# A change to a kernel

A Trainium2 kernel in Tile for eight cores. Each change is traced through the code before it is run; then its result is given, and at the end why.

## The inputs

From the reference program:

~~~python
D_MODEL = 1024
BATCH = 1
SEQ = 256
DEPTH = 2
ATTN_HEAD_DIM = 64
ATTN_HEADS = D_MODEL // 256
ATTN_V_DIM = 2 * ATTN_HEAD_DIM
ATTN_QK_WIDTH = ATTN_HEADS * 2 * ATTN_HEAD_DIM
ATTN_V_WIDTH = ATTN_HEADS * ATTN_V_DIM
Q_BLOCK = 128
ROPE_THETA = 10000.0
SSM_GROUP_CH = 16
SSM_GROUPS = D_MODEL // 32
SSM_WIDTH = SSM_GROUPS * SSM_GROUP_CH
SSM_STATE = 64
SSM_DT_MIN = 1e-3
SSM_DT_MAX = 1e-1
N_BRANCHES = 2
OFF_K = ATTN_QK_WIDTH
OFF_V = OFF_K + ATTN_QK_WIDTH
OFF_U = OFF_V + ATTN_V_WIDTH
OFF_G = OFF_U + SSM_WIDTH
IN_WIDTH = OFF_G + N_BRANCHES * D_MODEL
D_FF = 256 * ((8 * D_MODEL // 3 + 255) // 256)
N_EXPERTS = 8
TOP_K = 2
MOE_BLOCK = 256
RMS_EPS = 1e-6
kernel_name = "hybrid_diffattn_s5_moe_encoder"
~~~

The reference program's inputs, by name, type and shape, before any split over the cores:

~~~text
x: bfloat16 [1, 256, 1024]
norm_mix: bfloat16 [2, 1024]
w_in: bfloat16 [2, 1024, 4096]
attn_lambda: bfloat16 [2, 4, 64]
attn_subln: bfloat16 [2, 128]
ssm_lam_re: bfloat16 [2, 2, 32, 64]
ssm_lam_im: bfloat16 [2, 2, 32, 64]
ssm_log_dt: bfloat16 [2, 2, 32]
ssm_b_re: bfloat16 [2, 2, 32, 64, 16]
ssm_b_im: bfloat16 [2, 2, 32, 64, 16]
ssm_c_re: bfloat16 [2, 2, 32, 16, 64]
ssm_c_im: bfloat16 [2, 2, 32, 16, 64]
ssm_d: bfloat16 [2, 512]
w_glu: bfloat16 [2, 512, 512]
w_branch: bfloat16 [2, 2, 512, 1024]
w_out: bfloat16 [2, 1024, 1024]
norm_ffn: bfloat16 [2, 1024]
ffn_w1: bfloat16 [1, 1024, 2816]
ffn_w3: bfloat16 [1, 1024, 2816]
ffn_w2: bfloat16 [1, 2816, 1024]
moe_router: bfloat16 [1, 1024, 8]
moe_w1: bfloat16 [1, 8, 1024, 2816]
moe_w3: bfloat16 [1, 8, 1024, 2816]
moe_w2: bfloat16 [1, 8, 2816, 1024]
norm_final: bfloat16 [1024]
~~~

## The kernel

This version passes the check below. Parts that the changes do not touch are left out, as marked.

~~~python
import math
from collections import deque
from contextlib import ExitStack
import numpy as np
import ml_dtypes
import concourse.bass as bass
import concourse.tile as tile
from concourse import mybir
BF = mybir.dt.bfloat16
F32 = mybir.dt.float32
ALU = mybir.AluOpType
ACTF = mybir.ActivationFunctionType
AX = mybir.AxisListType
NK = 73
TWO_PI = 6.283185
MAGIC = 12582912.0
EPS = 1e-6
def input_shard_spec():
    ab = ("core_a", "core_b", "hbm")
    return {
        "x": (None, ab, None),
        "ssm_lam_re": (None, None, ab, None),
# ... lines 23 to 38 left out
def _consts():
# ... lines 40 to 43 left out
    mult = np.zeros((4, NK), np.float32)
    for d in range(2):
        for pair in range(2):
            c = d * 2 + pair
            mult[c, 0:4] = [0, 1, 2, 3] if d == 0 else [3, 2, 1, 0]
            mult[c, 4:8] = [1, 2, 3, 4] if d == 0 else [4, 3, 2, 1]
            mult[c, 8] = 1
            mult[c, 9:73] = 4 * np.arange(64)
    mult = np.broadcast_to(mult.reshape(-1), (128, 4 * NK))
# ... lines 53 to 65 left out
    cb = np.concatenate([ident, tri, ones], axis=1).astype(ml_dtypes.bfloat16)
    return cf, rope, cb
def kernel(tc, ins, outs):
    nc = tc.nc
    V, A, G, S, P = nc.vector, nc.scalar, nc.gpsimd, nc.sync, nc.tensor
# ... lines 71 to 74 left out
    RG = [list(range(8))]
    W0, W1, W2, W3 = 3, 5, 7, 8
    with ExitStack() as st:
        st.enter_context(tc.manual_schedule())
        cst = st.enter_context(tc.sbuf_pool(name="cst", bufs=1))
        big = st.enter_context(tc.sbuf_pool(name="big", bufs=1))
        ovl = st.enter_context(tc.sbuf_pool(name="ovl", bufs=1))
        wk = st.enter_context(tc.sbuf_pool(name="wk", bufs=1))
        exb = st.enter_context(tc.sbuf_pool(name="exb", bufs=1))
        ps = st.enter_context(tc.psum_pool(name="ps", bufs=5))
        pd = st.enter_context(tc.psum_pool(name="pd", bufs=1))
        pq = st.enter_context(tc.psum_pool(name="pq", bufs=2))
        def mmps(shape, dt=F32, name="mm"):
            return ps.tile(shape, dt, name=name, tag="mm")
        xb = wk.tile([128, 256], BF, name="xb")
        S.dma_start(out=xb[:], in_=ins["x"].rearrange("o j (fq f) -> (o j fq) f", fq=4))
        cf = cst.tile([128, cf_np.shape[1]], F32, name="cf")
        cb = cst.tile([128, 384], BF, name="cb")
        A.preload_act_table(ACTF.Exp)
        onesf = wk.tile([128, 128], F32, name="onesf")
        V.memset(onesf[:], 1.0)
        neghalf = cst.tile([128, 1], F32, name="neghalf")
        V.memset(neghalf[:], -0.5)
        wd = cst.tile([128, 512], BF, name="wd")
# ... lines 99 to 104 left out
        econ = cst.tile([128, 1], F32, name="econ")
        G.memset(econ[:], math.e)
        def gain(src, name, eng=S):
            t = cst.tile([128, 256], BF, name=name)
            ap = src.rearrange("(fq f) -> fq f", fq=4)
            apb = bass.AP(ap.tensor, ap.offset, [[0, 32], [256, 4], [1, 256]])
            return t, (lambda: eng.dma_start(out=t[:], in_=apb))
        g_mix, g_ffn = [None, None], [None, None]
        g_mix[0], ld_ = gain(ins["norm_mix"][0], "gmix0", S)
        ld_()
        dm = pd.tile([128, 512], F32, name="dm")
        def warm(n_):
            for i_ in range(n_):
                P.matmul(dm[:], wd[:, 0:128], wd[:], start=True, stop=True)
        def smps(shape, dt=F32, name="sm"):
            return pq.tile(shape, dt, name=name, tag="sm")
        raw = []
        def load_raw(l, go, go2):
            pr = wk.tile([8, 128], BF, name=f"pr{l}")
            ld = wk.tile([4, 2], BF, name=f"ld{l}")
            dd = wk.tile([2, 32], BF, name=f"dd{l}")
            bt = wk.tile([128, 2, 4, 16], BF, name=f"bt{l}")
            ct = wk.tile([64, 2, 128], BF, name=f"ct{l}")
# ... lines 128 to 141 left out
        lamt = [cst.tile([128, 4, 64], BF, name=f"lamt{l}") for l in range(2)]
        subln = cst.tile([128, 2], BF, name="subln")
        raw_late = []
        load_raw(0, lambda f, **k: f(**k), lambda f, **k: raw_late.append((f, k)))
        xn_r = [exb.tile([128, 8, 256], BF, name=f"xn_r{i}") for i in range(2)]
        rs_r = [exb.tile([128, 8, 256], BF, name=f"rs_r{i}") for i in range(2)]
        a_r = [exb.tile([128, 8, 128], BF, name="a_r")] * 2
        s_r = [exb.tile([128, 4, 256], BF, name="s_r")] * 2
        h_r = xn_r[1][:].rearrange("p a f -> p (a f)")
        g_r = exb.tile([128, 2], F32, name="g_r")
        o_r = xn_r[0]
        souts = [t[:] for t in (*xn_r, *rs_r, a_r[0], s_r[0], g_r)]
        xn_r = [xn_r[0], xn_r[1], xn_r[0]]
        rs_r = rs_r * 2
        cc = st.enter_context(tc.collective(replica_groups=RG, shared_outs=souts, sems=14))
        sems = list(cc.sems)
        def exchange(dst, src, dst_tile, **pat):
            sem = sems.pop(0)
            inc = cc.remote_dma_broadcast_einops(dst, src, remote_sem=sem, **pat)
            return lambda: cc.wait_inc(sem, inc, acquire=[dst_tile[:]])
        pid = S.partition_id()
        head = pid // 2
        half = pid % 2
        SYNC = mybir.DependencyInfo(mybir.DependencyClass.Sync, mybir.DependencyReason.DATA)
        pending = deque()
        def release(n, marker):
            for _ in range(n):
                if pending:
                    d = pending.popleft()()
                    tc.add_manual_dep(d.ins, marker.ins.name, SYNC, reason="load window")
        def defer(fn, *a, **k):
            pending.append(lambda: fn(*a, **k))
        NC1, NC2 = 256, 256 + 4 * NK + 128
        xcur = wk.tile([128, 256], F32, name="x0", tag="xcur", bufs=2)
        blk = cf[:, 0:128]
        mult = cf[:, NC1:NC1 + 4 * NK].rearrange("p (c k) -> p c k", c=4)
# ... lines 178 to 180 left out
        rk = cst.tile([128, 2, 128], F32, name="ropek")
        rq = cst.tile([128, 128], F32, name="ropeq")
        def load_win(l, go):
            w = ovl.tile([128, 8, 704], BF, name=f"win{l}", offset=0)
# ... lines 185 to 195 left out
            go[5](S.dma_start, out=w[:, :, 576:704], in_=src[:, :, bass.ds(3072 + pid * 128, 128)])
            return w
        def now(f, **k):
            f(**k)
        def u_now(f, **k):
            f(**k)
        def k_now(f, **k):
            f(**k)
            for f_, k_ in raw_late[:8]:
                f_(**k_)
            for f_, k_ in raw_late[8:]:
                raw_defer.append((f_, k_))
        raw_defer = []
        win = [load_win(0, [u_now, k_now, defer, defer, defer, defer]), None]
        def load_mix(l, go):
            def T(shape, name, o):
                return ovl.tile(shape, BF, name=f"{name}{l}", offset=11264 + o)
            wg = T([128, 4, 512], "wg", 0)
            wb0 = T([128, 4, 128], "wb0", 4096)
            wb1 = T([128, 4, 128], "wb1", 5120)
            wo = T([128, 1024], "wo", 6144)
            go(S.dma_start, out=wg[:], in_=ins["w_glu"][l].rearrange("(p k) n -> p k n", k=4))
            go(S.dma_start, out=wb1[:], in_=ins["w_branch"][l, 1].rearrange("(p k) n -> p k n", k=4))
            go(S.dma_start, out=wb0[:], in_=ins["w_branch"][l, 0].rearrange("(h e) n -> e h n", e=128))
            go(S.dma_start, out=wo[:], in_=ins["w_out"][l])
            return wg, wb0, wb1, wo
        for f_, k_ in raw_defer:
            defer(f_, **k_)
        mixw = [load_mix(0, defer), None]
        wr = cst.tile([128, 8, 8], F32, name="wr")
        wrb = wk.tile([128, 8, 8], BF, name="wrb")
        f1 = ovl.tile([128, 8, 352], BF, name="f1", offset=19456)
        f3 = ovl.tile([128, 8, 352], BF, name="f3", offset=19456 + 5632)
        f2 = ovl.tile([128, 3, 1024], BF, name="f2", offset=19456 + 11264)
        load_raw(1, defer, defer)
        for i, (nm, l) in enumerate((("norm_ffn", 0), ("norm_mix", 1))):
            t_, ld_ = gain(ins[nm][l], f"g{nm}{l}")
            (g_ffn if i == 0 else g_mix)[l] = t_
            pending.append(ld_)
        defer(S.dma_start, out=f1[:], in_=ins["ffn_w1"][0].rearrange("(k p) f -> p k f", p=128))
        defer(S.dma_start, out=f3[:], in_=ins["ffn_w3"][0].rearrange("(k p) f -> p k f", p=128))
        defer(S.dma_start, out=f2[:, 0:2], in_=ins["ffn_w2"][0, 0:256].rearrange("(k p) d -> p k d", p=128))
        defer(S.dma_start, out=f2[0:96, 2], in_=ins["ffn_w2"][0, 256:352])
        defer(S.dma_start, out=cf[:, NC2:], in_=cf_d[:, NC2:])
        defer(S.dma_start, out=cb[:, 128:384], in_=cb_d[:, 128:384])
        defer(S.dma_start, out=wrb[:], in_=ins["moe_router"][0].rearrange("(k p) e -> p k e", p=128))
        g_ffn[1], ld_ = gain(ins["norm_ffn"][1], "gffn1")
        pending.append(ld_)
        g_fin, ld_ = gain(ins["norm_final"], "gfin")
        pending.append(ld_)
        WINDOWS = dict(mixA0=25, mixB0=5, rs0=4, ag1=13, rs1=3, mixA1=6, mixB1=3, rs2=2)
        def insert(at, fn):
            tail = [pending.popleft() for _ in range(at)]
            rest = list(pending)
            pending.clear()
            pending.extend(tail)
            r = fn()
            pending.extend(rest)
            return r
        m1 = big.tile([128, 11, 8, 256], BF, name="m1", offset=0)
        m3a = big.tile([128, 5, 8, 256], BF, name="m3a", offset=45056)
        m3b = None
        mview = [ins[nm][0, 0].rearrange("(k p) (j c) -> j p k c", p=128, c=256) for nm in ("moe_w1", "moe_w3")]
        def load_m(i, j):
            t = m1[:, j] if i == 0 else (m3a[:, j] if j < 5 else m3b[:, j - 5])
            return S.dma_start(out=t, in_=mview[i][j])
        for j in range(11):
            defer(load_m, 0, j)
            defer(load_m, 1, j)
        def rstd_of(ssum_ps, n, name):
            ms = wk.tile([128, 1], F32, name="ms" + name, tag="ms", bufs=2)
            V.tensor_scalar(out=ms[:], in0=ssum_ps, scalar1=1.0 / n, scalar2=EPS, op0=ALU.mult, op1=ALU.add)
            r = wk.tile([128, 1], F32, name="rs" + name, tag="rstd", bufs=2)
            G.tensor_tensor(out=r[:], in0=ms[:], in1=neghalf[:], op=ALU.pow)
            return r
        def norm_rstd(x, name, hook=lambda i: None, w0=W0, w1=W1):
            sq = wk.tile([128, 256], F32, name="sq" + name, tag="sq", bufs=1)
            ss = wk.tile([128, 1], F32, name="ss" + name, tag="ss", bufs=2)
            A.activation(out=sq[:], in_=x[:], func=ACTF.Square, accum_out=ss[:])
            hook(0)
            warm(w0)
            pt = smps([128, 1], name="pt" + name)
            P.matmul(pt[:], blk, ss[:], start=True, stop=True)
            r = rstd_of(pt[:], 1024.0, name)
            hook(1)
            warm(w1)
            return r
        def norm_ag(x, g, dst, name, hook=lambda i: None, w0=W0, w1=W1, w2=W2):
            r = norm_rstd(x, name, hook, w0, w1)
            xn = wk.tile([128, 256], BF, name="xn" + name, tag="xn", bufs=2)
            V.scalar_tensor_tensor(out=xn[:], in0=x[:], scalar=r[:], in1=g[:], op0=ALU.mult, op1=ALU.mult)
            pt = smps([128, 2, 32, 4], BF, name="tp" + name)
            for dd in range(2):
                P.transpose(pt[:, dd].rearrange("p j q -> p (j q)"), xn[:, dd * 128:(dd + 1) * 128], identb)
            hook(2)
            pay = wk.tile([128, 4, 2, 32], BF, name="pay" + name, tag="pay", bufs=2)
            mk_ = V.tensor_copy(out=pay[:], in_=pt[:].rearrange("p d j q -> p q d j"))
            warm(w2)
            exchange(dst[:], pay[:].rearrange("p a b c -> p (a b c)"), dst, repeat="R p f -> S p R f")()
            return mk_
        def rs_xchg(part, dst):
            exchange(dst[:], part[:].rearrange("p t q f -> p (t q) f"), dst,
                     rearrange="R (S q) tf f -> S (q tf) R f", sizes=dict(q=16))()
        def rs_send(psums, scale, dst, name, scale_ap=None):
            part = wk.tile([128, 2, 4, 256], BF, name="part" + name, tag="part")
            for t in range(2):
                for n in range(2):
                    o = part[:, t, 2 * n:2 * n + 2].rearrange("p a b -> p (a b)")
                    sc = scale if scale_ap is None else scale_ap[:, t:t + 1]
                    if n == 0:
                        A.activation(out=o, in_=psums[t][n], func=ACTF.Copy, scale=sc)
                    else:
                        mk_ = V.tensor_scalar(out=o, in0=psums[t][n], scalar1=sc, scalar2=None, op0=ALU.mult)
            rs_xchg(part, dst)
            return mk_
        def rs_pre(x, name):
            acc = smps([128, 256], name="acc" + name)
            P.matmul(acc[:], identf, x[:], start=True, stop=False)
            return acc
        def rs_recv(acc, src, name):
            for r in range(8):
                P.matmul(acc[:], identb, src[:, r], start=False, stop=(r == 7))
            xn = wk.tile([128, 256], F32, name="x" + name, tag="xcur", bufs=2)
            V.tensor_copy(out=xn[:], in_=acc[:])
            return xn, acc
        mxst = ExitStack()
        wx = mxst.enter_context(tc.sbuf_pool(name="wx", bufs=1))
        smz = wx.tile([128, 2, 4, 4, 32], BF, name="smz")
        V.memset(smz[:], 0.0)
        caz = ovl.tile([128, 2, 4, 8, 32], BF, name="caz", offset=40960)
        V.memset(caz[:], 0.0)
        eyb = cst.tile([128, 128], BF, name="eyb")
        def bc(ap, shape):
            return ap.broadcast_to(shape)
        lams = [None, None]
        def pexp(o, i, shape):
            G.tensor_tensor(out=o, in0=econ[:].broadcast_to(shape) if len(shape) == 2 else econ[:].unsqueeze(2).broadcast_to(shape), in1=i, op=ALU.pow)
        def lam_prep(l):
            t = wx.tile([128, 2, 64], F32, name=f"lamp{l}", tag="lamp")
            G.tensor_tensor(out=t[:], in0=lamt[l][:, 0:4:2], in1=lamt[l][:, 1:4:2], op=ALU.mult)
            r = wx.tile([128, 2], F32, name=f"lamr{l}", tag="lamr")
            for i in range(2):
                A.activation(out=t[:, i], in_=t[:, i], func=ACTF.Copy, accum_out=r[:, i:i + 1])
            e = wx.tile([128, 2], F32, name=f"lame{l}", tag="lame")
            if l == 0:
                A.activation(out=e[:], in_=r[:], func=ACTF.Exp)
            else:
                pexp(e[:], r[:], [128, 2])
            lams[l] = e
        def lam_fin(l):
            e = lams[l]
            nl = cst.tile([128, 1], F32, name=f"nlam{l}")
            G.tensor_tensor(out=nl[:], in0=e[:, 1:2], in1=e[:, 0:1], op=ALU.subtract)
            G.tensor_scalar(out=nl[:], in0=nl[:], scalar1=-(0.8 - 0.6 * math.exp(-0.3 * l)), scalar2=None, op0=ALU.add)
            lams[l] = nl
        def s5_prep(l, out, wp):
            pr, ld, dd, bt, ct = raw[l]
            n = f"s5_{l}_"
            ldx = wp.tile([4, 2, 64], BF, name=n + "ldx")
            V.tensor_copy(out=ldx[:], in_=bc(ld[:].unsqueeze(2), [4, 2, 64]))
            tp = smps([128, 16], BF, name=n + "tp")
            P.transpose(tp[:, 0:8], pr[:], identb[0:8, 0:8])
            P.transpose(tp[:, 8:12], ldx[:].rearrange("p g q -> p (g q)"), identb[0:4, 0:4])
            par = wp.tile([128, 12], F32, name=n + "par")
            V.tensor_copy(out=par[:], in_=tp[:, 0:12])
            lre, lim, ldt = par[:, 0:4], par[:, 4:8], par[:, 8:12]
            dt = wp.tile([128, 4], F32, name=n + "dt")
            A.activation(out=dt[:], in_=ldt, func=ACTF.Exp)
            yield
            nn = wp.tile([128, 4], F32, name=n + "nn")
            n2 = wp.tile([128, 4], F32, name=n + "n2")
            V.tensor_tensor(out=nn[:], in0=lre, in1=lre, op=ALU.mult)
            V.tensor_tensor(out=n2[:], in0=lim, in1=lim, op=ALU.mult)
            V.tensor_tensor(out=nn[:], in0=nn[:], in1=n2[:], op=ALU.add)
            V.reciprocal(out=nn[:], in_=nn[:])
            yield
            rt = wp.tile([128, 2, 4], F32, name=n + "rt")
            V.tensor_tensor(out=rt[:, 0], in0=lre, in1=dt[:], op=ALU.mult)
            V.scalar_tensor_tensor(out=rt[:, 1], in0=lim, scalar=1.0 / (2 * math.pi), in1=dt[:], op0=ALU.mult, op1=ALU.mult)
            mg = wp.tile([128, 4, 9], F32, name=n + "mg")
            V.tensor_tensor(out=mg[:], in0=bc(rt[:, 0].unsqueeze(2), [128, 4, 9]), in1=mult[:, :, 0:9], op=ALU.mult)
            mge = wp.tile([128, 4, 9], F32, name=n + "mge")
# ... lines 378 to 380 left out
            ua = wp.tile([128, 2, 4, NK], F32, name=n + "ua")
            ua_at = wp.last
            V.tensor_tensor(out=ua[:, 1], in0=bc(rt[:, 1].unsqueeze(2), [128, 4, NK]), in1=mult, op=ALU.mult)
            rr = wp.tile([128, 2, 4, NK], F32, name=n + "rr")
# ... lines 385 to 389 left out
            trigs = wp.tile([128, 2, 4, 9], F32, name=n + "trig")
            A.activation(out=trigs[:], in_=rr[:, :, :, 0:9], func=ACTF.Sin, scale=TWO_PI)
            V.tensor_tensor(out=rr[:, :, :, 9:73], in0=ua[:, :, :, 9:73], in1=rr[:, :, :, 9:73], op=ALU.subtract)
            cps = smps([128, 2, 64], BF, name=n + "cps")
            for ri in range(2):
                P.transpose(cps[:, ri], ct[:, ri], identb[0:64, 0:64])
            cT = wp.tile([128, 2, 4, 16], F32, name=n + "cT")
            cv = cps[:].rearrange("p r (c h) -> p r c h", h=16)
            A.activation(out=cT[:], in_=cv, func=ACTF.Copy)
            trigb = wx.tile([128, 2, 4, 64], BF, name=n + "trigb", tag="trigb")
            A.activation(out=trigb[:], in_=rr[:, :, :, 9:73], func=ACTF.Sin, scale=TWO_PI)
            A.preload_act_table(ACTF.Silu if l else ACTF.Exp)
            lrn = wp.tile([128, 2, 4], F32, name=n + "lrn")
            V.tensor_tensor(out=lrn[:, 0], in0=lre, in1=nn[:], op=ALU.mult)
            V.tensor_tensor(out=lrn[:, 1], in0=lim, in1=nn[:], op=ALU.mult)
            yield
            pw = wp.tile([128, 2, 4, 9], F32, name=n + "pw")
            for ri in range(2):
                V.tensor_tensor(out=pw[:, ri], in0=mge[:], in1=trigs[:, ri], op=ALU.mult)
            m2 = wp.tile([128, 4, 4, 8, 16], F32, name=n + "m2")
            def prod(eng, o, a, pwv, k0, nk):
                eng.tensor_tensor(out=o, in0=bc(a.unsqueeze(2), [128, 4, nk, 16]),
                                  in1=bc(pwv[:, :, k0:k0 + nk].unsqueeze(3), [128, 4, nk, 16]), op=ALU.mult)
# ... lines 413 to 415 left out
            ww = wp.tile([128, 2, 4], F32, name=n + "ww")
            t1 = wp.tile([128, 4, 4], F32, name=n + "t1")
# ... lines 418 to 422 left out
            wq = wp.tile([128, 2, 4, 4], F32, name=n + "wq")
            q = wp.tile([128, 4, 4, 4], F32, name=n + "q")
# ... lines 425 to 430 left out
            m = wp.tile([128, 4, 4, 4, 16], F32, name=n + "m", at=ua_at)
            sm = smz
            def comb(eng, ri, i, op):
                for g in range(2):
                    hp = slice(64 * g, 64 * g + 64)
                    eng.tensor_tensor(out=sm[hp, ri, :, :, 16 * g:16 * g + 16], in0=m[hp, i], in1=m[hp, i + 1], op=op)
            prod(G, m[:, 2], bt[:, 0], wq[:, 1], 0, 4)
            prod(G, m[:, 3], bt[:, 1], wq[:, 0], 0, 4)
            dx = wp.tile([2, 4, 32], BF, name=n + "dx")
# ... lines 440 to 444 left out
            rho = wp.tile([128, 2, 4], F32, name=n + "rho")
# ... lines 446 to 452 left out
            sw = wx.tile([128, 2, 4, 128], BF, name=n + "sw", tag="sw")
# ... lines 454 to 463 left out
            dcol = wp.tile([128, 2], F32, name=n + "dcol")
            A.activation(out=dcol[:], in_=tpd[:], func=ACTF.Copy)
            dg = wp.tile([128, 2, 128], BF, name=n + "dg")
            for pair in range(2):
                G.tensor_scalar(out=dg[:, pair], in0=identf, scalar1=dcol[:, pair:pair + 1], scalar2=None, op0=ALU.mult)
            d0 = wx.tile([128, 4, 64], F32, name=n + "d0", tag="d0")
# ... lines 470 to 474 left out
            cac = wp.tile([128, 2, 4, 8, 16], BF, name=n + "cac", at=ua_at)
# ... lines 476 to 499 left out
            tt = wx.tile([128, 2, 4, 32], BF, name=n + "tt", tag="tt")
            A.activation(out=tt[:], in_=fg[:], func=ACTF.Copy)
            out.update(ca=ca, tt=tt)
        class Scratch:
            def __init__(self, base, size):
                self.off, self.end = base, base + size
            def tile(self, shape, dt, name, at=None):
                nb = int(np.prod(shape[1:])) * (2 if dt == BF else 4)
                nb = (nb + 31) // 32 * 32
                if at is None:
                    at = self.off
                    self.off += nb
                    assert self.off <= self.end, (self.off, self.end)
                t = big.tile(shape, dt, name=name, offset=at)
                self.last = at
                return t
        def start_prep(l):
            s5w[l] = {}
            return s5_prep(l, s5w[l], Scratch(45056 + 5 * 4096, 6 * 4096))
        def pump(g, k):
            if g is None:
                return
            for _ in range(k):
                if next(g, 0) == 0:
                    return
# ... lines 525 to 527 left out
        def hook0(i):
            if i == 0:
                A.dma_start(out=cf[:, NC1:NC2], in_=cf_d[:, NC1:NC2])
                G.affine_select(out=identf, in_=onesf[:], pattern=[[-1, 128]], compare_op=ALU.is_equal, fill=0.0, base=0, channel_multiplier=1)
            else:
                pump(gen0, 1)
# ... lines 534 to 536 left out
        V.tensor_copy(out=xcur[:], in_=xb[:])
        def mixer(l, x, mk0, gen=None):
            with tc.sbuf_pool(name=f"mx{l}", bufs=1) as wm:
                return mixer_(l, x, wm, mk0, gen)
        def mixer_(l, x, wm, mk0, gen):
            n = f"L{l}_"
            X = xn_r[2 * l]
# ... lines 544 to 547 left out
            def mov(k):
                return X[:, :, k * 32:(k + 1) * 32]
            xk = wk.tile([128, 8, 256], BF, name=n + "xk", tag="part")
# ... lines 551 to 560 left out
            u = wm.tile([128, 2, 64], BF, name=n + "u", tag="u")
# ... lines 562 to 569 left out
            vv = wm.tile([128, 2, 128], BF, name=n + "vv", tag="vv")
            kq = wm.tile([128, 3, 128], BF, name=n + "kq", tag="kq")
            t1 = wm.tile([128, 3, 2, 64], BF, name=n + "rt1", tag="rt1")
            t2 = wm.tile([128, 3, 2, 64], BF, name=n + "rt2", tag="rt2")
            def rope(src, cs, o, nt, hook=None):
                s4 = src.rearrange("p t (c e) -> p t c e", c=2)
                V.tensor_tensor(out=t1[:, o:o + nt], in0=s4, in1=bc(cs[:, :, 0:64].unsqueeze(2), [128, nt, 2, 64]), op=ALU.mult)
                if hook:
                    hook()
                for h in range(2):
                    V.tensor_tensor(out=t2[:, o:o + nt, :, 32 * h:32 * h + 32], in0=s4[:, :, :, 32 - 32 * h:64 - 32 * h],
                                    in1=bc(cs[:, :, 64 + 32 * h:96 + 32 * h].unsqueeze(2), [128, nt, 2, 32]), op=ALU.mult)
                V.tensor_tensor(out=kq[:, o:o + nt], in0=t1[:, o:o + nt].rearrange("p t c e -> p t (c e)"),
                                in1=t2[:, o:o + nt].rearrange("p t c e -> p t (c e)"), op=ALU.add)
# ... lines 584 to 599 left out
            kqT = wm.tile([128, 3, 128], BF, name=n + "kqTs", tag="kqT")
# ... lines 601 to 608 left out
            zc = wm.tile([128, 2, 4, 64], F32, name=n + "zc", tag="zc")
            zs = wm.tile([128, 2, 4, 64], F32, name=n + "zs", tag="zs")
            zi = wm.tile([128, 2, 4, 64], F32, name=n + "zi", tag="zi")
# ... lines 612 to 617 left out
            xs = wm.tile([128, 2, 4, 66], BF, name=n + "xs", tag="xs")
            G.memset(xs[:, :, :, 0:1], 0.0)
            pump(gen, 1)
            pt = wm.tile([128, 2, 256], BF, name=n + "p", tag="p")
            mx = wm.tile([128, 2], F32, name=n + "mx", tag="mx")
            den = wm.tile([128, 2], F32, name=n + "den", tag="den")
# ... lines 624 to 630 left out
            def gates(g):
                for k in range(8):
                    P.matmul(gp[:, g], w[:, k, 448 + 128 * g:576 + 128 * g], mov(k), start=(k == 0), stop=(k == 7))
# ... lines 634 to 638 left out
            wT = wm.tile([128, 2, 2, 128], BF, name=n + "wT", tag="wT")
            for c in range(2):
                wtp = smps([128, 2, 128], BF, name=n + f"wtp{c}")
                for i in range(2):
                    P.transpose(wtp[:, i], pt[:, c, i * 128:(i + 1) * 128], identb)
                A.activation(out=wT[:, c], in_=wtp[:], func=ACTF.Copy)
            pump(gen, 99)
            A.preload_act_table(ACTF.Gelu)
            op = smps([128, 2, 128], name=n + "op")
            for c in range(2):
                for t in range(2):
# ... lines 650 to 656 left out
            sg = cst.tile([128, 1], F32, name=f"sg{l}")
            G.tensor_scalar(out=sg[:], in0=subln[:, l:l + 1], scalar1=1.0 - lam_init, scalar2=None, op0=ALU.mult)
            z = wm.tile([128, 2, 4, 64], BF, name=n + "z", tag="z")
# ... lines 660 to 662 left out
            th = wm.tile([128, 2, 256], BF, name=n + "th", tag="th")
            yc = wm.tile([128, 2, 4, 64], BF, name=n + "yc", tag="yc")
            ys = wm.tile([128, 2, 4, 64], BF, name=n + "ys", tag="ys")
# ... lines 666 to 671 left out
            pump(gen, 99)
            yp = mmps([64, 4, 64], name=n + "yp")
            for ps_ in range(2):
                for pair in range(2):
# ... lines 676 to 683 left out
            cl = wm.tile([128, 1], F32, name=n + "cl", tag="cl")
            V.tensor_tensor(out=cl[:], in0=den[:, 1:2], in1=nlam[:], op=ALU.mult)
            o1 = wm.tile([128, 128], F32, name=n + "o1", tag="o1")
            V.tensor_scalar(out=o1[:], in0=op[:, 1], scalar1=cl[:], scalar2=None, op0=ALU.mult)
            V.scalar_tensor_tensor(out=o1[:], in0=op[:, 0], scalar=den[:, 0:1], in1=o1[:], op0=ALU.mult, op1=ALU.add)
            osq = wm.tile([128, 128], F32, name=n + "osq", tag="osq")
            oss = wm.tile([128, 1], F32, name=n + "oss", tag="oss")
            sb = wm.tile([64, 64, 4], BF, name=n + "sb", tag="sb")
            A.activation(out=sb[:].rearrange("p i k -> p k i"), in_=yp[:], func=ACTF.Gelu)
            A.activation(out=osq[:], in_=o1[:], func=ACTF.Square, accum_out=oss[:])
            r = rstd_of(oss[:], 128.0, n + "a")
            ws = exchange(s_r[l][:], sb[:].rearrange("p i k -> p (i k)"), s_r[l], repeat="R (x k) f -> S (R x) k f", sizes=dict(k=4))
            ab = wm.tile([128, 128], BF, name=n + "ab", tag="ab")
            V.tensor_scalar(out=ab[:], in0=o1[:], scalar1=r[:], scalar2=None, op0=ALU.mult)
            warm(6)
            atp = smps([128, 128], BF, name=n + "atp")
            P.transpose(atp[:], ab[:], identb)
            aT = wm.tile([128, 128], BF, name=n + "aT", tag="aT")
            mka = V.tensor_scalar(out=aT[:], in0=atp[:], scalar1=sg[:], scalar2=None, op0=ALU.mult)
            wa = exchange(a_r[l][:], aT[:], a_r[l], repeat="R p f -> S p R f")
            A.activation(out=th[:], in_=gp[:], func=ACTF.Tanh, scale=0.5)
            G.tensor_scalar(out=th[:, 0], in0=th[:, 0], scalar1=2.0, scalar2=2.0, op0=ALU.mult, op1=ALU.add)
            G.tensor_scalar(out=th[:, 1], in0=th[:, 1], scalar1=1.0, scalar2=None, op0=ALU.add)
            warm(3)
            release(WINDOWS[f"mixB{l}"], mka)
            ws()
            tg = wm.tile([128, 4, 256], BF, name=n + "tg", tag="zc")
            s2 = wm.tile([128, 4, 256], BF, name=n + "s2", tag="zs")
            ba = mmps([128, 256], name=n + "ba")
            m01 = wm.tile([128, 2, 256], BF, name=n + "m0", tag="m01")
            m0, m1_ = m01[:, 0], m01[:, 1]
            for k in range(4):
                zp = mmps([128, 256], name=n + f"zp{k}")
                for k2 in range(4):
                    P.matmul(zp[:], wg[:, k2, k::4], s_r[l][:, k2], start=(k2 == 0), stop=(k2 == 3))
                A.activation(out=tg[:, k], in_=zp[:], func=ACTF.Tanh, scale=0.5)
                V.scalar_tensor_tensor(out=s2[:, k], in0=tg[:, k], scalar=1.0, in1=s_r[l][:, k], op0=ALU.add, op1=ALU.mult)
            wa()
            for h in range(4):
                P.matmul(ba[:], wb0[:, h], a_r[l][:, 2 * h:2 * h + 2].rearrange("p a b -> p (a b)"), start=(h == 0), stop=(h == 3))
            V.tensor_tensor(out=m0, in0=th[:, 0], in1=ba[:], op=ALU.mult)
            bs = mmps([128, 256], name=n + "bs")
            outp = [[None, None], [None, None]]
            def wo0(t):
                for nn in range(2):
                    o = mmps([128, 512], name=n + f"wo{t}{nn}")
                    P.matmul(o[:], m0[:, t::2], wo[:, nn * 512:(nn + 1) * 512], start=True, stop=False)
                    outp[t][nn] = o[:]
            for k in range(4):
                P.matmul(bs[:], wb1[:, k], s2[:, k], start=(k == 0), stop=(k == 3))
# ... lines 734 to 736 left out
            for t in range(2):
                for nn in range(2):
                    P.matmul(outp[t][nn], m1_[:, t::2], wo[:, nn * 512:(nn + 1) * 512], start=False, stop=True)
            return rs_send(outp, 0.25, rs_r[2 * l], n + "wo")
        mk_rs0 = mixer(0, xcur, mk_ag0, gen0)
        mixw[1] = insert(6, lambda: load_mix(1, defer))
        release(WINDOWS["rs0"], mk_rs0)
        acc_ = rs_pre(xcur, "L0_mx")
        warm(2)
        gen = start_prep(1)
        pump(gen, 2)
        warm(W3)
        x1, x1p = rs_recv(acc_, rs_r[0], "L0_mx")
        fst = ExitStack()
        fp_ = fst.enter_context(tc.sbuf_pool(name="ffp", bufs=1))
        mk_ag1 = norm_ag(x1p, g_ffn[0], xn_r[1], "ffn0")
        release(WINDOWS["ag1"], mk_ag1)
        pump(gen, 4)
        warm(3)
        X = xn_r[1]
        hm = fp_.tile([128, 3, 256], BF, name="hm")
        for f in range(3):
            fw = 128 if f < 2 else 96
            pa = mmps([128, 256], name=f"fa{f}")
            pb = mmps([128, 256], name=f"fb{f}")
            for wt_, pp in ((f1, pa), (f3, pb)):
                for k in range(8):
                    P.matmul(pp[0:fw], wt_[:, k, f * 128:f * 128 + fw], X[:, :, k * 32:(k + 1) * 32], start=(k == 0), stop=(k == 7))
            tb = fp_.tile([128, 256], BF, name=f"ftb{f}", tag="ftb", bufs=2)
            A.activation(out=tb[0:fw], in_=pa[0:fw], func=ACTF.Silu)
            V.tensor_tensor(out=hm[0:fw, f], in0=tb[0:fw], in1=pb[0:fw], op=ALU.mult)
            if f < 2:
                pump(gen, 1)
        outp = [[None, None], [None, None]]
        for t in range(2):
            for nn in range(2):
                o = mmps([128, 512], name=f"f2o{t}{nn}")
                for f in range(3):
                    fw = 128 if f < 2 else 96
                    P.matmul(o[:], hm[0:fw, f, t::2], f2[0:fw, f, nn * 512:(nn + 1) * 512], start=(f == 0), stop=(f == 2))
                outp[t][nn] = o[:]
        mk_rs1 = rs_send(outp, 1.0, rs_r[1], "f2")
        A.preload_act_table(ACTF.Exp)
        release(WINDOWS["rs1"], mk_rs1)
        acc_ = rs_pre(x1, "f2")
        pump(gen, 2)
        warm(W3)
        x2, x2p = rs_recv(acc_, rs_r[1], "f2")
        fst.close()
        mk_ag2 = norm_ag(x2p, g_mix[1], xn_r[2], "mix1")
        pump(gen, 99)
        m3b = big.tile([128, 6, 8, 256], BF, name="m3b", offset=45056 + 5 * 4096)
        mk_rs2 = mixer(1, x2, mk_ag2)
        A.preload_act_table(ACTF.Silu)
        acc_ = rs_pre(x2, "L1_mx")
        warm(W3)
        mxst.close()
        wo_ = st.enter_context(tc.sbuf_pool(name="wo_", bufs=1))
        m2w = ovl.tile([128, 4, 22, 256], BF, name="m2w", offset=0)
        w2v = ins["moe_w2"][0, 0].rearrange("(f p) (dq c) -> dq p f c", p=128, c=256)
        for dq in range(4):
            for f in (0, 11):
                defer(S.dma_start, out=m2w[:, dq, f:f + 11], in_=w2v[dq][:, f:f + 11])
        release(WINDOWS["rs2"], mk_rs2)
        V.tensor_copy(out=wr[:], in_=wrb[:])
        mo = [mmps([128, 2, 256], name=f"mo_{i}") for i in range(3)]
        for t_ in mo:
            V.memset(t_[:], 0.0)
        x3, x3p = rs_recv(acc_, rs_r[2], "L1_mx")
        sq = wk.tile([128, 256], F32, name="sqmoe", tag="sq", bufs=1)
        ss = wk.tile([128, 1], F32, name="ssmoe", tag="ss", bufs=2)
        A.activation(out=sq[:], in_=x3p[:], func=ACTF.Square, accum_out=ss[:])
        hf = wo_.tile([128, 256], F32, name="hf")
        V.tensor_tensor(out=hf[:], in0=x3[:], in1=g_ffn[1][:], op=ALU.mult)
        pt = smps([128, 2], name="ptmoe")
        P.matmul(pt[:, 0:1], blk, ss[:], start=True, stop=True)
        P.matmul(pt[0:32, 1:2], blk[:, ::4], ss[:], start=True, stop=True)
        r = rstd_of(pt[:, 0:1], 1024.0, "moe")
        hTp = mmps([128, 2, 32, 4], F32, name="hTp")
        for dd in range(2):
            P.transpose(hTp[:, dd].rearrange("p j q -> p (j q)"), hf[:, dd * 128:(dd + 1) * 128], identf)
        hT = wo_.tile([128, 4, 2, 32], F32, name="hT")
        V.tensor_copy(out=hT[:], in_=hTp[:].rearrange("p d j q -> p q d j"))
        ms2 = wo_.tile([32, 1], F32, name="ms2")
        V.tensor_scalar(out=ms2[:], in0=pt[0:32, 1:2], scalar1=1.0 / 1024.0, scalar2=EPS, op0=ALU.mult, op1=ALU.add)
        r32 = wo_.tile([32, 1], F32, name="r32")
        G.tensor_tensor(out=r32[:], in0=ms2[:], in1=neghalf[0:32], op=ALU.pow)
        hb = wo_.tile([128, 256], BF, name="hb")
        mkh = V.scalar_tensor_tensor(out=hb[:], in0=x3p[:], scalar=r[:], in1=g_ffn[1][:], op0=ALU.mult, op1=ALU.mult)
        release(1, mkh)
        wh = exchange(xn_r[1][:], hb[:], xn_r[1], repeat="R (q tf) f -> S (R q) tf f", sizes=dict(q=16))
        lg = smps([32, 8], F32, name="lg")
        for k in range(8):
            P.matmul(lg[:], hT[:, k // 2, k % 2], wr[:, k], start=(k == 0), stop=(k == 7))
        warm(6)
        lgs = wo_.tile([32, 8], F32, name="lgs")
        V.tensor_copy(out=lgs[:], in_=lg[:])
        tops = wo_.tile([32, 8], F32, name="tops")
        V.max(out=tops[:], in_=lgs[:])
        msum = wo_.tile([32, 1], F32, name="msum")
        V.tensor_tensor(out=msum[:], in0=tops[:, 0:1], in1=tops[:, 1:2], op=ALU.add)
        ga = wo_.tile([32, 8], F32, name="ga")
        V.scalar_tensor_tensor(out=ga[:], in0=bc(msum[:], [32, 8]), scalar=-0.5, in1=lgs[:], op0=ALU.mult, op1=ALU.add)
        gt = wo_.tile([32, 8], F32, name="gt")
        A.activation(out=gt[:], in_=ga[:], func=ACTF.Tanh, scale=r32[:])
        gm = wo_.tile([32, 8], F32, name="gm")
        V.tensor_tensor(out=gm[:], in0=lgs[:], in1=bc(tops[:, 1:2], [32, 8]), op=ALU.is_ge)
        gg = wo_.tile([32, 8], F32, name="gg")
        mkg = V.scalar_tensor_tensor(out=gg[:], in0=gt[:], scalar=1.0, in1=gm[:], op0=ALU.add, op1=ALU.mult)
        wgt = exchange(g_r[:], gg[:], g_r, rearrange="R (q t) S -> S (R q) t", sizes=dict(t=2))
        release(99, mkg)
        wh()
        wgt()
        mk = wo_.tile([128, 2], BF, name="mk")
        V.tensor_scalar(out=mk[:], in0=g_r[:], scalar1=0.0, scalar2=None, op0=ALU.is_gt)
        pp = smps([128, 3], name="pos")
        for c in range(2):
            P.matmul(pp[:, 2:3], ones, mk[:, c:c + 1], start=(c == 0), stop=(c == 1))
        P.matmul(pp[:, 0:1], tri, mk[:, 0:1], start=True, stop=True)
        P.matmul(pp[:, 1:2], tri, mk[:, 1:2], start=True, stop=False)
        P.matmul(pp[:, 1:2], ones, mk[:, 0:1], start=False, stop=True)
        warm(3)
        mkf = wo_.tile([128, 2], F32, name="mkf")
        V.tensor_scalar(out=mkf[:], in0=g_r[:], scalar1=0.0, scalar2=None, op0=ALU.is_gt)
        cnti = wo_.tile([1, 2], mybir.dt.int32, name="cnti")
        V.tensor_scalar(out=cnti[0:1, 0:1], in0=pp[0:1, 2:3], scalar1=1.0, scalar2=None, op0=ALU.max)
        pos = wo_.tile([128, 3], F32, name="poss")
        V.tensor_copy(out=pos[:], in_=pp[:])
        def load_reg(i, mxv):
            rg = P.shape_register(i)
            P.move_shape([rg], [[(1, P.value_load(cnti[0:1, i:i + 1], min_val=1, max_val=mxv))]])
            return rg
        sel = wo_.tile([128, 2, 256], BF, name="sel")
        for t in range(2):
            V.tensor_scalar(out=sel[:, t], in0=iota, scalar1=pos[:, t:t + 1], scalar2=mkf[:, t:t + 1], op0=ALU.is_equal, op1=ALU.mult)
        V.tensor_scalar(out=pos[0:1, 2:3], in0=pos[0:1, 2:3], scalar1=128.0, scalar2=511.0, op0=ALU.is_gt, op1=ALU.mult)
        V.tensor_scalar(out=cnti[0:1, 1:2], in0=pos[0:1, 2:3], scalar1=1.0, scalar2=None, op0=ALU.add)
        rn = load_reg(0, 256)
        xe = wo_.tile([128, 8, 256], BF, name="xe")
        for k in range(8):
            xp = mo[k % 3][:, (k // 3) % 2]
            for t in range(2):
                P.matmul(xp.shape_from_register(rn), h_r[:, t * 1024 + k * 128:t * 1024 + (k + 1) * 128], sel[:, t].shape_from_register(rn), start=(t == 0), stop=(t == 1))
            if k % 2 == 0:
                V.tensor_copy(out=xe[:, k], in_=xp)
            else:
                A.activation(out=xe[:, k], in_=xp, func=ACTF.Copy)
        selT = wo_.tile([128, 2, 2, 128], BF, name="selT")
        gs = wo_.tile([128, 2], F32, name="gs")
        he = wo_.tile([128, 22, 256], BF, name="he")
        def wsl(f, k):
            j, h = f // 2, (f % 2) * 128
            a = m1[:, j, k, h:h + 128]
            b = m3a[:, j, k, h:h + 128] if j < 5 else m3b[:, j - 5, k, h:h + 128]
            return a, b
        for f in range(22):
            pa, pb = mo[f % 3][:, 0], mo[f % 3][:, 1]
            for i, pp_ in ((0, pa), (1, pb)):
                for k in range(8):
                    P.matmul(pp_.shape_from_register(rn), wsl(f, k)[i], xe[:, k].shape_from_register(rn), start=(k == 0), stop=(k == 7))
            tb = wo_.tile([128, 256], BF, name=f"mtb{f}", tag="ftb", bufs=2)
            A.activation(out=tb[:], in_=pa, func=ACTF.Silu)
            V.tensor_tensor(out=he[:, f], in0=tb[:], in1=pb, op=ALU.mult)
            if f == 4:
                rc = load_reg(1, 512)
                stp = smps([128, 2, 2, 128], BF, name="stp")
                for c in range(2):
                    for t in range(2):
                        P.transpose(stp[:, c, t], sel[:, t, c * 128:(c + 1) * 128], identb)
                V.tensor_copy(out=selT[:], in_=stp[:])
                V.tensor_scalar(out=gs[:], in0=g_r[:], scalar1=0.5, scalar2=None, op0=ALU.mult)
        ye = wo_.tile([128, 2, 1024], BF, name="ye")
        outp = [[None, None], [None, None]]
        def finish_db(db, yt):
            tpp = smps([128, 2, 128], BF, name=f"ytp{db}")
            for c in range(2):
                P.transpose(tpp[:, c], yt[:, c * 128:(c + 1) * 128], identb)
            if db % 2 == 0:
                V.tensor_copy(out=ye[:, :, db * 128:(db + 1) * 128], in_=tpp[:])
            else:
                A.activation(out=ye[:, :, db * 128:(db + 1) * 128], in_=tpp[:], func=ACTF.Copy)
        partm = wk.tile([128, 2, 4, 256], BF, name="partmoe", tag="part")
        def evac(nn):
            for t in range(2):
                o = partm[:, t, 2 * nn:2 * nn + 2].rearrange("p a b -> p (a b)")
                if t == 0:
                    A.activation(out=o, in_=outp[t][nn], func=ACTF.Copy, scale=gs[:, t:t + 1])
                else:
                    V.tensor_scalar(out=o, in0=outp[t][nn], scalar1=gs[:, t:t + 1], scalar2=None, op0=ALU.mult)
        def combine(nn):
            for t in range(2):
                o = mmps([128, 512], name=f"mo{t}{nn}")
                for c in range(2):
                    om, ym = o[:], ye[:, c, nn * 512:(nn + 1) * 512]
                    if c == 1:
                        om, ym = om.shape_from_register(rc), ym.shape_from_register(rc)
                    P.matmul(om, selT[:, c, t], ym, start=(c == 0), stop=(c == 1))
                outp[t][nn] = o[:]
        prev = None
        for db in range(8):
            yp_ = mo[(db + 1) % 3][:, (db // 3) % 2]
            for f in range(22):
                P.matmul(yp_.shape_from_register(rn), m2w[:, db // 2, f, (db % 2) * 128:(db % 2) * 128 + 128], he[:, f].shape_from_register(rn), start=(f == 0), stop=(f == 21))
            yt = wo_.tile([128, 256], BF, name=f"yt{db}", tag="yt", bufs=2)
            if db % 2 == 0:
                A.activation(out=yt[:], in_=yp_, func=ACTF.Copy)
            else:
                V.tensor_copy(out=yt[:], in_=yp_)
            if prev is not None:
                finish_db(*prev)
            if db == 5:
                combine(0)
                evac(0)
            prev = (db, yt)
        finish_db(*prev)
        combine(1)
        evac(1)
        rs_xchg(partm, rs_r[3])
        acc_ = rs_pre(x3, "moe")
        warm(W3)
        x4, x4p = rs_recv(acc_, rs_r[3], "moe")
        r = norm_rstd(x4p, "fin")
        ob = wo_.tile([128, 256], BF, name="ob")
        V.scalar_tensor_tensor(out=ob[:], in0=x4p[:], scalar=r[:], in1=g_fin[:], op0=ALU.mult, op1=ALU.mult)
        exchange(o_r[:], ob[:], o_r, repeat="R p f -> S p R f")()
        S.dma_start(out=outs[0].rearrange("o (R j) (fq f) -> (o j fq) R f", R=8, fq=4), in_=o_r[:])
~~~

## The check

Each version is built for the chip and then run in the instruction-level simulator with its race detector on. The run must end, and the outputs must be finite and agree with the reference within bounds. A version can fail by a data race, a semaphore race, a deadlock, NaN or inf, wrong values, a read of memory that it has not written, or a refusal by the build. The simulator fills memory that was never written with NaN and refuses most reads of bytes that still belong to an earlier tile. Tile gives a tile its slot at its first write; tiles of one tag take their slots in the order in which the code first writes them, while other ready work may be reordered; a deadlock over slots is found when the kernel is built.

## Change 1, to the kernel above

~~~diff
--- before.py
+++ after.py
@@ -153,7 +153,7 @@
         souts = [t[:] for t in (*xn_r, *rs_r, a_r[0], s_r[0], g_r)]
         xn_r = [xn_r[0], xn_r[1], xn_r[0]]
         rs_r = rs_r * 2
-        cc = st.enter_context(tc.collective(replica_groups=RG, shared_outs=souts, sems=14))
+        cc = st.enter_context(tc.collective(replica_groups=RG, shared_outs=souts, sems=15))
         sems = list(cc.sems)
         def exchange(dst, src, dst_tile, **pat):
             sem = sems.pop(0)
@@ -316,8 +316,12 @@
             for r in range(8):
                 P.matmul(acc[:], identb, src[:, r], start=False, stop=(r == 7))
             xn = wk.tile([128, 256], F32, name="x" + name, tag="xcur", bufs=2)
-            V.tensor_copy(out=xn[:], in_=acc[:])
             return xn, acc
+        def copy_hook(x, xp):
+            def f(i):
+                if i == 0:
+                    V.tensor_copy(out=x[:], in_=xp[:])
+            return f
         mxst = ExitStack()
         wx = mxst.enter_context(tc.sbuf_pool(name="wx", bufs=1))
         smz = wx.tile([128, 2, 4, 4, 32], BF, name="smz")
@@ -749,7 +753,7 @@
         x1, x1p = rs_recv(acc_, rs_r[0], "L0_mx")
         fst = ExitStack()
         fp_ = fst.enter_context(tc.sbuf_pool(name="ffp", bufs=1))
-        mk_ag1 = norm_ag(x1p, g_ffn[0], xn_r[1], "ffn0")
+        mk_ag1 = norm_ag(x1p, g_ffn[0], xn_r[1], "ffn0", copy_hook(x1, x1p))
         release(WINDOWS["ag1"], mk_ag1)
         pump(gen, 4)
         warm(3)
@@ -783,7 +787,7 @@
         warm(W3)
         x2, x2p = rs_recv(acc_, rs_r[1], "f2")
         fst.close()
-        mk_ag2 = norm_ag(x2p, g_mix[1], xn_r[2], "mix1")
+        mk_ag2 = norm_ag(x2p, g_mix[1], xn_r[2], "mix1", copy_hook(x2, x2p))
         pump(gen, 99)
         m3b = big.tile([128, 6, 8, 256], BF, name="m3b", offset=45056 + 5 * 4096)
         mk_rs2 = mixer(1, x2, mk_ag2)
@@ -799,7 +803,7 @@
                 defer(S.dma_start, out=m2w[:, dq, f:f + 11], in_=w2v[dq][:, f:f + 11])
         release(WINDOWS["rs2"], mk_rs2)
         V.tensor_copy(out=wr[:], in_=wrb[:])
-        mo = [mmps([128, 2, 256], name=f"mo_{i}") for i in range(3)]
+        mo = [mmps([128, 2, 256], name=f"mo_{i}") for i in range(5)]
         for t_ in mo:
             V.memset(t_[:], 0.0)
         x3, x3p = rs_recv(acc_, rs_r[2], "L1_mx")
@@ -807,28 +811,29 @@
         ss = wk.tile([128, 1], F32, name="ssmoe", tag="ss", bufs=2)
         A.activation(out=sq[:], in_=x3p[:], func=ACTF.Square, accum_out=ss[:])
         hf = wo_.tile([128, 256], F32, name="hf")
-        V.tensor_tensor(out=hf[:], in0=x3[:], in1=g_ffn[1][:], op=ALU.mult)
+        V.tensor_tensor(out=hf[:], in0=x3p[:], in1=g_ffn[1][:], op=ALU.mult)
+        V.tensor_copy(out=x3[:], in_=x3p[:])
         pt = smps([128, 2], name="ptmoe")
         P.matmul(pt[:, 0:1], blk, ss[:], start=True, stop=True)
         P.matmul(pt[0:32, 1:2], blk[:, ::4], ss[:], start=True, stop=True)
         r = rstd_of(pt[:, 0:1], 1024.0, "moe")
-        hTp = mmps([128, 2, 32, 4], F32, name="hTp")
+        hTp = mo[4][:, 0].rearrange("p (d j q) -> p d j q", d=2, q=4)
         for dd in range(2):
             P.transpose(hTp[:, dd].rearrange("p j q -> p (j q)"), hf[:, dd * 128:(dd + 1) * 128], identf)
         hT = wo_.tile([128, 4, 2, 32], F32, name="hT")
-        V.tensor_copy(out=hT[:], in_=hTp[:].rearrange("p d j q -> p q d j"))
+        V.tensor_copy(out=hT[:], in_=hTp.rearrange("p d j q -> p q d j"))
+        warm(1)
         ms2 = wo_.tile([32, 1], F32, name="ms2")
         V.tensor_scalar(out=ms2[:], in0=pt[0:32, 1:2], scalar1=1.0 / 1024.0, scalar2=EPS, op0=ALU.mult, op1=ALU.add)
         r32 = wo_.tile([32, 1], F32, name="r32")
         G.tensor_tensor(out=r32[:], in0=ms2[:], in1=neghalf[0:32], op=ALU.pow)
         hb = wo_.tile([128, 256], BF, name="hb")
         mkh = V.scalar_tensor_tensor(out=hb[:], in0=x3p[:], scalar=r[:], in1=g_ffn[1][:], op0=ALU.mult, op1=ALU.mult)
-        release(1, mkh)
         wh = exchange(xn_r[1][:], hb[:], xn_r[1], repeat="R (q tf) f -> S (R q) tf f", sizes=dict(q=16))
         lg = smps([32, 8], F32, name="lg")
         for k in range(8):
             P.matmul(lg[:], hT[:, k // 2, k % 2], wr[:, k], start=(k == 0), stop=(k == 7))
-        warm(6)
+        warm(7)
         lgs = wo_.tile([32, 8], F32, name="lgs")
         V.tensor_copy(out=lgs[:], in_=lg[:])
         tops = wo_.tile([32, 8], F32, name="tops")
@@ -869,12 +874,12 @@
         sel = wo_.tile([128, 2, 256], BF, name="sel")
         for t in range(2):
             V.tensor_scalar(out=sel[:, t], in0=iota, scalar1=pos[:, t:t + 1], scalar2=mkf[:, t:t + 1], op0=ALU.is_equal, op1=ALU.mult)
-        V.tensor_scalar(out=pos[0:1, 2:3], in0=pos[0:1, 2:3], scalar1=128.0, scalar2=511.0, op0=ALU.is_gt, op1=ALU.mult)
+        V.tensor_scalar(out=pos[0:1, 2:3], in0=pos[0:1, 2:3], scalar1=128.0, scalar2=255.0, op0=ALU.is_gt, op1=ALU.mult)
         V.tensor_scalar(out=cnti[0:1, 1:2], in0=pos[0:1, 2:3], scalar1=1.0, scalar2=None, op0=ALU.add)
         rn = load_reg(0, 256)
         xe = wo_.tile([128, 8, 256], BF, name="xe")
         for k in range(8):
-            xp = mo[k % 3][:, (k // 3) % 2]
+            xp = mo[k % 5][:, (k // 5) % 2]
             for t in range(2):
                 P.matmul(xp.shape_from_register(rn), h_r[:, t * 1024 + k * 128:t * 1024 + (k + 1) * 128], sel[:, t].shape_from_register(rn), start=(t == 0), stop=(t == 1))
             if k % 2 == 0:
@@ -898,7 +903,7 @@
             A.activation(out=tb[:], in_=pa, func=ACTF.Silu)
             V.tensor_tensor(out=he[:, f], in0=tb[:], in1=pb, op=ALU.mult)
             if f == 4:
-                rc = load_reg(1, 512)
+                rc = load_reg(1, 256)
                 stp = smps([128, 2, 2, 128], BF, name="stp")
                 for c in range(2):
                     for t in range(2):
@@ -916,22 +921,22 @@
             else:
                 A.activation(out=ye[:, :, db * 128:(db + 1) * 128], in_=tpp[:], func=ACTF.Copy)
         partm = wk.tile([128, 2, 4, 256], BF, name="partmoe", tag="part")
-        def evac(nn):
+        def combine(qq):
+            nn, h = qq // 2, (qq % 2) * 256
             for t in range(2):
-                o = partm[:, t, 2 * nn:2 * nn + 2].rearrange("p a b -> p (a b)")
-                if t == 0:
-                    A.activation(out=o, in_=outp[t][nn], func=ACTF.Copy, scale=gs[:, t:t + 1])
-                else:
-                    V.tensor_scalar(out=o, in0=outp[t][nn], scalar1=gs[:, t:t + 1], scalar2=None, op0=ALU.mult)
-        def combine(nn):
-            for t in range(2):
-                o = mmps([128, 512], name=f"mo{t}{nn}")
+                if h == 0:
+                    outp[t][nn] = mmps([128, 512], name=f"mo{t}{nn}")[:]
                 for c in range(2):
-                    om, ym = o[:], ye[:, c, nn * 512:(nn + 1) * 512]
+                    om, ym = outp[t][nn][:, h:h + 256], ye[:, c, qq * 256:(qq + 1) * 256]
                     if c == 1:
                         om, ym = om.shape_from_register(rc), ym.shape_from_register(rc)
                     P.matmul(om, selT[:, c, t], ym, start=(c == 0), stop=(c == 1))
-                outp[t][nn] = o[:]
+            for t in range(2):
+                o, i = partm[:, t, qq], outp[t][nn][:, h:h + 256]
+                if t == 0:
+                    A.activation(out=o, in_=i, func=ACTF.Copy, scale=gs[:, t:t + 1])
+                else:
+                    V.tensor_scalar(out=o, in0=i, scalar1=gs[:, t:t + 1], scalar2=None, op0=ALU.mult)
         prev = None
         for db in range(8):
             yp_ = mo[(db + 1) % 3][:, (db // 3) % 2]
@@ -944,13 +949,11 @@
                 V.tensor_copy(out=yt[:], in_=yp_)
             if prev is not None:
                 finish_db(*prev)
-            if db == 5:
-                combine(0)
-                evac(0)
+            if db in (2, 4, 6):
+                combine(db // 2 - 1)
             prev = (db, yt)
         finish_db(*prev)
-        combine(1)
-        evac(1)
+        combine(3)
         rs_xchg(partm, rs_r[3])
         acc_ = rs_pre(x3, "moe")
         warm(W3)
@@ -958,5 +961,8 @@
         r = norm_rstd(x4p, "fin")
         ob = wo_.tile([128, 256], BF, name="ob")
         V.scalar_tensor_tensor(out=ob[:], in0=x4p[:], scalar=r[:], in1=g_fin[:], op0=ALU.mult, op1=ALU.mult)
-        exchange(o_r[:], ob[:], o_r, repeat="R p f -> S p R f")()
-        S.dma_start(out=outs[0].rearrange("o (R j) (fq f) -> (o j fq) R f", R=8, fq=4), in_=o_r[:])
+        ov = outs[0].rearrange("o (R j) (fq f) -> (o j fq) R f", R=8, fq=4)
+        ws = [exchange(o_r[64 * i:64 * i + 64], ob[64 * i:64 * i + 64], o_r, repeat="R p f -> S p R f") for i in range(2)]
+        for i in range(2):
+            ws[i]()
+            (S if i == 0 else A).dma_start(out=ov[64 * i:64 * i + 64], in_=o_r[64 * i:64 * i + 64])
~~~

### Trace

1. The diff in order.
 - Collective `sems` goes from 14 to 15.
 - `rs_recv` loses its `V.tensor_copy` into `xn` (tag `xcur`, 2 slots). `copy_hook` is added and passed to the `ffn0` and `mix1` norms.
 - `mo` grows from 3 to 5 tiles of tag `mm` (5 banks).
 - `hf` reads `x3p`, and `x3` is copied after it.
 - `hTp` becomes a view of `mo[4][:, 0]`.
 - One `warm(1)` is added, `release(1, mkh)` is removed, and `warm(6)` becomes `warm(7)`.
 - The `rc` values become 1 or 256.
 - The `xe` loop rotates over five tiles.
 - `combine` works on quarters of 256 columns, absorbs `evac`, and runs at db 2, 4, 6 and after the loop.
 - The final exchange and output DMA are split in two halves of 64 partitions.

2. Semaphores: are 15 enough? `norm_ag` runs for the first norm (its call is left out; `mk_ag0` is used), for `ffn0` and for `mix1`: 3. `rs_xchg` runs four times: 7. Each mixer makes `ws` and `wa`: 11. `wh` and `wgt` make 13. The final exchange pops two: 15. The last `sems.pop(0)` takes the last entry, and every transfer keeps its own semaphore.

3. Who writes `x1` before it is read? In `norm_rstd` the square reads `x1p`, then `hook(0)` issues `V.tensor_copy(out=x[:], in_=xp[:])`; calls with 1 and 2 do nothing. The next reader is `rs_pre(x1, "f2")`, much later. `x2` is filled the same way before `mixer(1, x2, ...)` and `rs_pre(x2, "L1_mx")`. `x3` has its own copy before `rs_pre(x3, "moe")`. `x4` is neither written nor read: the final norm and `ob` use `x4p`. With no first write it takes no slot.

4. Tag `xcur` over two slots: x0, x1, x2, x3 are first written in that order. x2 needs x0's slot, whose last printed reader is `rs_pre(xcur, "L0_mx")`. x3 needs x1's slot, last read by `rs_pre(x1, "f2")`. Both reads precede the new writes on paths that do not wait for them.

5. Does the later copy hold a `pq` bank into a cycle? In `norm_ag`, `acc` holds one bank and `pt` the other. `tp` needs one of them: `pt` is free after `rstd_of` reads it, with nothing dependent on `tp`. The copy precedes that read on VectorE. ScalarE's square and VectorE's copy both read acc's bank, and the Trainium skill's PSUM page counts even two reads as a collision; Tile's bank tracking serializes two engines on one bank of one tensor, so they are ordered.

6. `hf` takes `x3p` from PSUM and `g_ffn[1]` from SBUF, so only one PSUM tensor input on VectorE, which that PSUM page allows. `hb` already mixes the two memories likewise. `lg` later needs a `pq` bank; `acc` frees after `hb`, `pt` after `ms2` and `r`, all ahead of it.

7. The five `mo` tiles: can the memsets get five banks? The preceding `mm` holders are the four `outp` tiles of mixer 1 and earlier ones. `rs_send` empties all four before the memsets are issued, and its reads depend on nothing later. The slots come free.

8. The `hTp` view: 256 fp32 columns split as d=2, j=32, q=4, with steps 128, 4, 1, the same as the old tile. Transposes go to columns 0-127 and 128-255, after the memset. `hT` copies them out. At k=4 the `xe` loop writes `mo[4][:, 0]` with `start=True` over `rn` columns. Columns past `rn` hold old transposed values instead of zeros; is that harmful? They are finite, and they reach only `xe` columns past `rn`, which the next matmuls exclude by `xe[:, k].shape_from_register(rn)`. The harm does not arise.

9. The `xe` loop: k=0 uses mo[0][:,0], k=3 mo[3][:,0], k=4 mo[4][:,0], k=5 mo[0][:,1], k=7 mo[2][:,1]. Each matmul group closes before the next in the bank, so clearing written-bits loses no partial sum. `mo[3]` and `mo[4]` have no accessor after this loop: the f loop uses `f % 3` and the db loop `(db + 1) % 3`.

10. Slots for `combine`: the dangerous place. At db=2, qq=0 asks for two `mm` tiles while mo_0, mo_1, mo_2 still have uses at db 5, 6 and 7. Were slots handed out in strict rotation, `mo00` would ask for mo_0's bank, PE would stand before db=5, and a cycle would follow. Tile instead takes a slot from a free pool once a tile's accessors are done; mo_3 and mo_4 are released after the `xe` copies. So `mo00` and `mo10` get those two banks. At db=4, qq=1 has h=256 and allocates nothing. At db=6, qq=2 asks for two; the first pair was last read in qq=1's evacuation, and mo_0 was last read at db=5. The request can be met.

11. Are the `ye` columns ready? At db=2 `finish_db` handles db 1, and db 0 was done at db=1: columns 0-255, exactly qq=0. At db=4, db 2 and 3 are finished: 256-511. At db=6, 4 and 5. After the loop, 6 and 7: 768-1023. `partm[:, t, qq]` covers qq 0 to 3, every element before `rs_xchg`.

12. Accumulation in quarters: for h=0, c=0 has `start=True` over 256 columns, c=1 adds over `rc` columns. `255 * flag + 1` gives 1 or 256, matching the 256-wide view and `load_reg(1, 256)`. When h=256 starts, it clears the bank's bits but not data, as the PSUM page states, and the h=0 group is already complete and evacuated. With `rc`=1 the count is at most 128, so the second-half selection is zero and the one added column receives zero times finite data: `yt` is copied whole from `yp_`, whose columns past `rn` hold finite leftovers.

13. Removed `release(1, mkh)`: a load pops later. `release(99, mkg)` follows before `m1` and `m2w` are first read. Nothing printed between the two markers reads a late expert weight, and the front of the queue (router, gains) lies ahead of the 22 `load_m` entries; the exact count rests partly on `load_raw` and `load_win`, left out. `mkg` depends on none of these loads. The extra `warm` matmuls rewrite only `dm`.

14. Final exchange: each half sends `ob[64i:64i+64]` to the same partitions of `o_r`, shape [64, 8, 256]. Does half 0's store read data in flight? It reads partitions 0-63, after `ws[0]()` on its own semaphore; half 1's after `ws[1]()`. `acquire=[dst_tile[:]]` names the whole tile, which broadens local ordering: the second wait may also follow the first store's reads. Sends were both issued before either wait, so no send depends on a wait and no cycle forms. The two stores touch disjoint rows, and SP and ACT may both issue DMA.

15. Peers write `o_r`, the storage of `xn_r[0]`, used last as mixer 1's X. A peer reaches this send only after receiving this core's `rs_r[3]` part, which depends on mixer 1's results. Splitting keeps that order.

16. No step ends in a fault. The riskiest new access is the first write of `mo00` at db=2; it is closed by `mo[(db + 1) % 3]`, which leaves mo_3 and mo_4 released, with the free-pool rule. Residual risk lies there, in the unwritten `x4`, and in the whole-tile acquire. The forecast is that the version passes.

Verdict before the run: it passes the check (chance of passing: 79 in 100).

### Result

The version passed the check.

## Why change 1 passed

A near version deadlocked:

~~~text
concourse.bass_interp.DeadlockException: Deadlock detected!
Tile hTp_1581 (needed by I-1582, InstMatmult from kernel.py::817) is waiting for a slot of tag 'sm' of pool 'pq' (bufs=2); all of that tag's slots are held by accL1_mx_1531, ptmoe_1574.
If the tiles on a line above must be live at the same time, raise bufs= for their tag or give some of them another tag.
Core 0, ins I-1583, InstMatmult from kernel.py::817 deadlocked waiting for instruction I-1582, InstMatmult from kernel.py::817 to start in instruction I-1583
Core 0, ins I-1585, InstTensorCopy from kernel.py::819 deadlocked waiting for instruction I-1583, InstMatmult from kernel.py::817 to complete in instruction I-1585
[cut]
~~~

From that version to this one (the hunks that bear on the fault; 9 others are left out):

~~~diff
--- before.py
+++ after.py
@@ -808,14 +812,15 @@
         A.activation(out=sq[:], in_=x3p[:], func=ACTF.Square, accum_out=ss[:])
         hf = wo_.tile([128, 256], F32, name="hf")
-        V.tensor_tensor(out=hf[:], in0=x3[:], in1=g_ffn[1][:], op=ALU.mult)
+        V.tensor_tensor(out=hf[:], in0=x3p[:], in1=g_ffn[1][:], op=ALU.mult)
+        V.tensor_copy(out=x3[:], in_=x3p[:])
         pt = smps([128, 2], name="ptmoe")
         P.matmul(pt[:, 0:1], blk, ss[:], start=True, stop=True)
         P.matmul(pt[0:32, 1:2], blk[:, ::4], ss[:], start=True, stop=True)
         r = rstd_of(pt[:, 0:1], 1024.0, "moe")
-        hTp = smps([128, 2, 32, 4], F32, name="hTp")
+        hTp = mo[4][:, 0].rearrange("p (d j q) -> p d j q", d=2, q=4)
         for dd in range(2):
             P.transpose(hTp[:, dd].rearrange("p j q -> p (j q)"), hf[:, dd * 128:(dd + 1) * 128], identf)
         hT = wo_.tile([128, 4, 2, 32], F32, name="hT")
-        V.tensor_copy(out=hT[:], in_=hTp[:].rearrange("p d j q -> p q d j"))
+        V.tensor_copy(out=hT[:], in_=hTp.rearrange("p d j q -> p q d j"))
         warm(1)
         ms2 = wo_.tile([32, 1], F32, name="ms2")
~~~

The tightest place is tag `sm`, with `bufs=2`. When the transposes of `hf` are reached, both slots are live. `accL1_mx` is still to be read by `hb` through `x3p[:]`, and `ptmoe` by `ms2` through `pt[0:32, 1:2]`. On VectorE both reads stand after the `hT` copy, which needs the transposes.

The near version asked for a third slot: `hTp = smps([128, 2, 32, 4], F32, name="hTp")`. The message names the first links of that cycle. `hTp_1581`, needed by I-1582, waits for a slot of `sm` held by `accL1_mx_1531` and `ptmoe_1574`; I-1583 waits for I-1582, and the tensor copy I-1585 for I-1583. That `ms2` and `hb` wait behind I-1585 is read from the code, since the message is cut.

Here `hTp = mo[4][:, 0].rearrange(...)` takes no slot, so the copy, `ms2` and `hb` run, and `lg` then finds a free one. The old kernel's `mmps` tile was protected by three `mo` tiles in the five `mm` slots. With `range(5)` a new `mm` tile would find all five held (not run). Borrowing is sound in order: the memset of `mo[4]` comes first, `hT` reads the view, and the `xe` group at k=4 overwrites it afterwards. The deciding rule, a slot stays taken until its tile's last accessor, comes from the message and Tile.

On a chip. No chip run of this version is shown, and a pass in the simulator leaves that open.

The trace in hindsight. The forecast was right. Steps 6 and 8 decide it without joining the facts: step 6 has `acc` freed by `hb` and `pt` by `ms2`, step 8 makes `hTp` a view. Neither says that a third `sm` tile would have stopped VectorE before both reads, so step 16's riskiest place, `mo00`, is not the one the near run exposed.

On step 14's "the second wait may also follow the first store's reads": `cc.wait_inc` executes nothing by default; later accesses of `o_r` wait.

The recounts hold: 15 semaphores, `mo` uses at db 5, 6 and 7. The pass settles in the simulator the doubts on `mo00`, unwritten `x4` and whole-tile acquire. Step 13 rested partly on left-out `load_raw` and `load_win`.

To carry over. When a change moves a PSUM tile between tags or fills a tag, list at the tile's first write which slots of that tag are held, and check that a slot is free or that at least one holder's remaining reads and writes do not wait for the new tile, neither by data nor by standing on an in-order engine behind an instruction that needs the new tile.
